# A change to a kernel

A Trainium2 kernel in Tile. Each change is traced through the code before it is run; then its result is given, and at the end why.

## The inputs

From the reference program:

~~~python
D_MODEL = 1024
BATCH = 1
SEQ = 128
DEPTH = 2
DEC_BATCH = 1
DEC_SEQ = 1024
PAST_LEN = 128
GRID_W = 64
HEAD_DIM = 64
NA_WIDTH = D_MODEL // 4
NA_HEADS = NA_WIDTH // HEAD_DIM
NA_WIN_R = 8
NA_WIN_C = 16
MLA_WIDTH = D_MODEL // 2
MLA_V = 64
MLA_HEADS = MLA_WIDTH // MLA_V
MLA_NOPE = 64
MLA_ROPE = 32
MLA_Q_RANK = 3 * D_MODEL // 8
MLA_KV_RANK = D_MODEL // 4
SGU_WIDTH = D_MODEL // 4
SGU_GROUPS = 4
SGU_CHUNK = 128
D_FF = 11 * D_MODEL // 4
CONV_W = 3
ROPE_THETA = 10000.0
EPS = 1e-6
Q_BLOCK = 128
NEG_INF = -1e30
NA_SCALE = HEAD_DIM ** -0.5
MLA_SCALE = (MLA_NOPE + MLA_ROPE) ** -0.5
PROJ_SIZES = (NA_WIDTH, NA_WIDTH, NA_WIDTH, MLA_Q_RANK, MLA_KV_RANK, MLA_ROPE, 2 * SGU_WIDTH)
IN_WIDTH = sum(PROJ_SIZES)
kernel_name = 'hybrid_na_mla_sgu_diffusion_step'
~~~

The reference program's inputs, by name, type and shape:

~~~text
x_prompt: float32 [1, 128, 1024]
x_sample: float32 [1, 1024, 1024]
cache_na_k: float32 [1, 2, 128, 4, 64]
cache_na_v: float32 [1, 2, 128, 4, 64]
cache_mla_ckv: float32 [1, 2, 128, 256]
cache_mla_krope: float32 [1, 2, 128, 32]
c: float32 [1, 1024]
c_ctx: float32 [1024]
w_mod: float32 [2, 1024, 6144]
b_mod: float32 [2, 6144]
g_mix: float32 [2, 1024]
w_in: float32 [2, 1024, 1952]
na_rpb: float32 [2, 4, 15, 31]
g_cq: float32 [2, 384]
w_uq: float32 [2, 384, 768]
g_ckv: float32 [2, 256]
w_ukv: float32 [2, 256, 1024]
g_sgu: float32 [2, 256]
w_sgu: float32 [2, 4, 128, 128]
b_sgu: float32 [2, 4, 128]
w_out: float32 [2, 1024, 1024]
g_ffn: float32 [2, 1024]
w_ffn_in: float32 [2, 1024, 5632]
ffn_conv_w: float32 [2, 3, 5632]
ffn_conv_b: float32 [2, 5632]
w_ffn_out: float32 [2, 2816, 1024]
g_final: float32 [1024]
~~~

## The kernel

This version passes the check below. Parts that the changes do not touch are left out, as marked.

~~~python
from contextlib import ExitStack
import numpy as np
import concourse.bass as bass
import concourse.tile as tile
from concourse import mybir
from concourse._compat import with_exitstack
F32 = mybir.dt.float32
F32R = mybir.dt.float32r
I32 = mybir.dt.int32
BF16 = mybir.dt.bfloat16
AF = mybir.ActivationFunctionType
ALU = mybir.AluOpType
AX = mybir.AxisListType
PSUM = bass.MemoryType.PSUM
DRAM = bass.MemoryType.DRAM
L = 2
D = 1024
T = 1152
G = 384
EPS = 1e-6
NEG = -1e30
NA_SCALE = 0.125
MLA_SCALE = float(np.float32(96.0) ** np.float32(-0.5))
FF = 22
# ... lines 25 to 34 stand in the diff
V_GM, V_GF, V_GCQ, V_GCKV, V_CB, V_CW, V_BM, V_GFIN = 0, 8, 16, 19, 21, 65, 197, 245
NVEC = 253
def wtiles(c):
    n = 8 * CHUNKS[c]
    per = 8 if c == LAST else {2: 8, 3: 6}[CHUNKS[c]]
    return per, n // per
def _sched():
    starts = np.cumsum([0] + CHUNKS).tolist()
    out = [("in", i) for i in range(CHUNKS[0])]
    for c in range(1, len(CHUNKS)):
        n = CHUNKS[c] if c == LAST else 1
        out += [("in", starts[c] + i) for i in range(n)]
        out.append(("out", c - 1, starts[c - 1]))
        out += [("in", starts[c] + i) for i in range(n, CHUNKS[c])]
    out.append(("out", LAST, starts[-2]))
    return out
SCHED = _sched()
class WeightStream:
# ... lines 53 to 58 left out
    def _load(self, j):
        while len(self.loaded) <= j and len(self.loaded) < len(self.e):
            ap, n, kind = self.e[len(self.loaded)]
            raw = self.K.wr.tile([128, 1024], F32, tag="wraw", name="wraw")
            self.K.nc.sync.dma_start(out=raw[:, 0:n], in_=ap)
            self.loaded.append(raw)
# ... lines 65 to 70 left out
            t = self.K.wh.tile([128, 2, 1024], F32R, tag="whl", name="whl")
# ... lines 72 to 107 left out
class Kern:
    def __init__(self, ctx, tc, io):
        self.ctx, self.tc, self.nc, self.io = ctx, tc, tc.nc, io
        P = lambda name, bufs, **kw: ctx.enter_context(tc.tile_pool(name=name, bufs=bufs, **kw))
        self.cp = P("cst", 1)
        self.sp = P("slot", 34)
        self.wr = P("wr", 2)
        self.wh = P("wh", 2)
        self.wm = P("wm", 1)
# ... lines 117 to 121 left out
        self.pS = P("pS", NS, space=PSUM, reuse_waits="tile")
        self.pT = P("pT", 7 - NS, space=PSUM, reuse_waits="tile")
        self.pO = P("pO", 1, space=PSUM, reuse_waits="tile")
    def slot(self, name, dt=F32):
        return self.sp.tile([128, T], dt, tag="s", name=name)
    def tmp(self, name="tmp", dt=F32):
        return self.tmp_p.tile([128, 512], dt, tag="tmp", name=name)
    def sqt(self):
        return self.sq_p.tile([128, G], F32, tag="sq", name="sq")
    def st(self, name):
        return self.st_p.tile([128, 32], F32, tag="st", name=name)
# ... lines 133 to 138 left out
    def mm3(self, ps, wh, wl, xh, xl, n, order=None):
# ... lines 140 to 149 left out
        self.I = c[:, C_I:C_I + 128]
        self.Perm = c[:, C_P:C_P + 128]
        self.cmask = c[:, C_CM:C_CM + 64]
# ... lines 153 to 169 left out
            t = self.ptp.tile([128, 1024], F32, tag="pt", name="sc")
# ... lines 171 to 173 left out
    def mod_tile(self, l, t, conds=(0, 1), raw=None):
        nc = self.nc
        if raw is None:
            raw = self.wm.tile([128, 1024], F32, tag="wm", name="wm")
            nc.sync.dma_start(out=raw, in_=self.io["wmodT"][l, t])
        for c in conds:
            i = nc.vector.scalar_tensor_tensor(
                out=self.junk[:, 0:1024], in0=raw, scalar=1.0, in1=self.sc[c], op0=ALU.mult, op1=ALU.mult,
                accum_out=self.mpart[:, t, c:c + 1])
        return i
    def mod_finish(self, l, c0, c1, conds=(0, 1)):
# ... lines 185 to 207 left out
        for _ in range(3):
# ... lines 209 to 212 left out
    def sq_begin(self, direct):
        self.sumsq, self.direct, self.srcs = self.slot("sumsq"), direct, {}
        self.sqn, self.sqx = 0, None
    def sq_add(self, k, x, g, eng=None):
        nc = self.nc
        cs = slice(g * G, (g + 1) * G)
        sq = lambda o: nc.scalar.activation(out=o, in_=x[:, cs], func=AF.Square)
        if k == 0:
            self.srcs[g] = [self.sumsq[:, cs]]
            sq(self.srcs[g][0])
        elif k in self.direct.get(g, ()):
            if self.sqn % 3 == 0:
                self.sqx = self.slot("sqx")
            o = self.sqx[:, self.sqn % 3 * G:self.sqn % 3 * G + G]
            self.sqn += 1
            sq(o)
            self.srcs[g].append(o)
        else:
            t = self.sqt()
            sq(t)
            (eng or nc.gpsimd).tensor_tensor(out=self.srcs[g][0], in0=self.srcs[g][0], in1=t, op=ALU.add)
    def stats(self, srcs, onecol, ps):
        for j in range(3):
            for i, s in enumerate(srcs):
                self.nc.tensor.matmul(ps[:, j:j + 1], s[:, j * 128:(j + 1) * 128], self.ones[:, onecol:onecol + 1],
                                      start=(i == 0), stop=(i == len(srcs) - 1))
    def bcast(self, ps, y):
        for i in range(3):
            self.nc.tensor.matmul(ps[:, i * 128:(i + 1) * 128], y[:, i:i + 1].to_broadcast([128, 128]),
                                  self.I, start=True, stop=True)
    def rstd(self, srcs, onecol, bank, bcast=True):
        self.stats(srcs, onecol, bank[:, 384:387])
        y = self.rsqrt(bank[:, 384:387], 3)
        if bcast:
            self.bcast(bank, y)
        return bank[:, 0:G] if bcast else (bank, y)
    def sbank(self, name):
        return self.pS.tile([128, 512], F32, tag="S", name=name)
    def bank(self, name):
        return self.pT.tile([128, 512], F32, tag="T", name=name)
    def obank(self, name):
        return self.pO.tile([128, 512], F32, tag="O", name=name)
    def anybank(self, name):
        self.nb += 1
        return self.sbank(name) if self.nb % 2 else self.bank(name)
    def norm_group(self, x, l, a, shc, g, f, R=None):
        nc = self.nc
        R = self.rstd(self.srcs.pop(g), 0, self.obank("R")) if R is None else R
        for k in range(8):
            t = self.tmp("nt")[:, 0:G]
            hi, lo = f.h(k, g), f.l(k, g)
            fused = k in LO_DVE
            if not fused:
                i = nc.vector.tensor_tensor(out=t, in0=x[k][:, g * G:(g + 1) * G], in1=R, op=ALU.mult)
            for c0, c1, cond in self.segs(g):
                o = slice(c0 - g * G, c1 - g * G)
                al, sh = a[:, k, cond:cond + 1], self.m(l, shc, k, cond)
                if fused:
                    nc.vector.scalar_tensor_tensor(out=t[:, o], in0=x[k][:, c0:c1], scalar=al, in1=R[:, o],
                                                   op0=ALU.mult, op1=ALU.mult)
                    nc.scalar.activation(out=hi[:, o], in_=t[:, o], func=AF.Identity, bias=sh)
                    i = nc.vector.scalar_tensor_tensor(out=lo[:, o], in0=t[:, o], scalar=sh, in1=hi[:, o].bitcast(F32),
                                                       op0=ALU.add, op1=ALU.subtract)
                else:
                    nc.scalar.activation(out=t[:, o], in_=t[:, o], func=AF.Identity, bias=sh, scale=al)
# ... lines 278 to 280 left out
    def wx(self, ps, W, f, g, n=8, w=128, w0=0, order=None):
        self.mm3(ps, lambda k: W[0][:, w0 + k * w:w0 + (k + 1) * w], lambda k: W[1][:, w0 + k * w:w0 + (k + 1) * w],
                 lambda k: f.h(k, g), lambda k: f.l(k, g), n, order)
    def xw(self, ps, f, t, W, w, n=8):
# ... lines 285 to 287 left out
    def proj(self, W, f, n=8, w=128, order=(0, 1, 2)):
        for g in order:
            ps = self.bank("pj")[:, 0:G]
            self.wx(ps, W, f, g, n, w)
            yield g, slice(g * G, (g + 1) * G), ps
    def tok_weights(self, kper, w):
        his, los = [], []
        for k0 in range(0, 8, kper):
            n = (min(8, k0 + kper) - k0) * w
            _, raw = self.W.next()
            hi, lo = self.slot("twh", F32R), self.slot("twl", F32R)
            self.hilo(hi[:, 0:n], lo[:, 0:n], raw[:, 0:n], pool=KN["twp"])
            his.append(hi)
            los.append(lo)
        f = lambda a: lambda k: a[k // kper][:, (k % kper) * w:(k % kper + 1) * w]
        return f(his), f(los)
    def mixer(self, l, box):
        f, norm = box.pop()
        odram = self.dp.tile([4, 128, T], F32, name=f"odram{l}")
# ... lines 307 to 319 left out
    def sgu(self, l, f, odram, order, norm):
# ... lines 321 to 357 left out
        for j, g in enumerate(order):
            if j == KN["wj"]:
                W = self.tok_weights(3, 320)
# ... lines 361 to 370 left out
        sm = self.st("sm")
        nc.vector.tensor_scalar(out=sm[:, 0:9], in0=ss[:, 0:9], scalar1=1.0 / 256, scalar2=None, op0=ALU.mult)
        y = self.rsqrt(sm[:, 0:9], 9)
        def mix():
            oc = [self.slot("oc") for _ in range(2)]
            vt = lambda t: vg[t // 3][:, (t % 3) * 256:(t % 3) * 256 + 256]
# ... lines 377 to 396 left out
    def latents(self, l, f):
        nc = self.nc
        raws, sums = [], []
        for n in (3, 2):
            s = self.slot("ssum")
            for i in range(n):
                W, _ = self.W.next()
                r = self.slot("lat")
                for g, cs, ps in self.proj(W, f):
# ... lines 406 to 408 left out
                    else:
                        t = self.tmp("lsq")
                        nc.scalar.activation(out=t[:, 0:G], in_=r[:, cs], func=AF.Square)
                        nc.gpsimd.tensor_tensor(out=s[:, cs], in0=s[:, cs], in1=t[:, 0:G], op=ALU.add)
                raws.append(r)
                if l == 0:
                    self.mod_some(0, KN["ml"])
            sums.append(s)
        return raws[:3], raws[3:], sums
    def lat_norm(self, l, cq, ckv, sums):
        nc, vec = self.nc, self.vec[l]
        for g in range(3):
            cs = slice(g * G, (g + 1) * G)
            for raws, onecol, gcol, bank in ((ckv, 2, V_GCKV, self.obank), (cq, 1, V_GCQ, self.sbank)):
                R = self.rstd([sums[onecol - 1][:, cs]], onecol, bank("R"))
                for k, r in enumerate(raws):
                    nc.vector.scalar_tensor_tensor(out=r[:, cs], in0=r[:, cs], scalar=vec[:, gcol + k:gcol + k + 1],
                                                   in1=R, op0=ALU.mult, op1=ALU.mult)
        for k in range(2):
            nc.sync.dma_start(out=self.io["nckv"][l, k], in_=ckv[k][:, 0:128])
    def emit_T(self, u, i):
        nc = self.nc
        blocks = u["tb"][i]
        n = len(blocks) * 128
        Tt = self.bank("T")
        for b, (s, pc) in enumerate(blocks):
            nc.tensor.transpose(Tt[:, b * 128:(b + 1) * 128], u["P"][s][:, pc:pc + 128], self.I)
        if i % 2 == 0:
            u["pt"] = self.ptp.tile([128, 1024], F32, tag="pt", name="PT")
        PT = u["pt"][:, (i % 2) * 512:(i % 2) * 512 + n]
        (nc.scalar.copy if u["cp"][i] == "A" else nc.vector.tensor_copy)(PT, Tt[:, 0:n])
        u["PT"][i] = PT
    def emit_PV(self, u, i):
        nc = self.nc
        if i == 0:
            u["O"] = self.obank("O")
            u["nop"] = [0, 0]
        PT = u["PT"].pop(i)
        for w, c0, n, o0, grp in u["pv"][i]:
            u["nop"][grp] += 1
            nc.tensor.matmul(u["O"][64 * grp:64 * grp + 64, o0:o0 + n], w, PT[:, c0:c0 + n],
                             start=(u["nop"][grp] == 1), stop=(u["nop"][grp] == u["tot"][grp]))
# ... lines 451 to 499 stand in the diff
        qk = {nm: self.dp.tile([4, 128, T], F32, name=f"{nm}dram{l}") for nm in "qk"}
        for nm in ("q", "k"):
            for i in range(2):
                W, _ = self.W.next()
                H, Lo = self.slot("qkh", F32R), self.slot("qkl", F32R)
                for g, cs, ps in self.proj(W, f):
                    if nm == "k":
                        if g == 0:
                            t = self.tmp("nk")
                            nc.scalar.copy(t[:, 0:128], ps[:, 0:128])
                            nc.sync.dma_start(out=io["nk"][l, i], in_=t[:, 0:128])
                        self.hilo(H[:, cs], Lo[:, cs], ps)
                    else:
                        nc.scalar.mul(H[:, cs], ps, -NA_SCALE)
                        nc.vector.scalar_tensor_tensor(out=Lo[:, cs], in0=ps, scalar=-NA_SCALE, in1=H[:, cs].bitcast(F32),
                                                       op0=ALU.mult, op1=ALU.subtract)
                for p, t in enumerate((H, Lo)):
                    nc.sync.dma_start(out=qk[nm][2 * i + p], in_=t.bitcast(F32))
                if l == 0:
                    self.mod_some(0, KN["mq"])
                if (nm, i) in KN["early"]:
                    for z in KN["early"][nm, i]:
# ... lines 522 to 525 left out
        st = {}
        def head(h):
            i, hh = h // 2, h % 2
            ck = self.tmp("ck")
            nc.scalar.dma_start(out=ck[:, 0:128], in_=io["cak"][l, i])
            rows = slice(64 * hh, 64 * hh + 64)
            QH, QL, KS = self.slot("QH", F32R), self.slot("QL", F32R), self.slot("KS", F32R)
# ... lines 533 to 535 left out
                    nc.scalar.dma_start(out=Q[o, :].bitcast(F32), in_=qk["q"][2 * i + p, rows, :])
            for p, o in enumerate((rows, other)):
                nc.scalar.dma_start(out=KS[o, 128:T].bitcast(F32), in_=qk["k"][2 * i + p, rows, 128:T])
                nc.scalar.dma_start(out=ksv[o, h, :].bitcast(F32), in_=qk["k"][2 * i + p, rows, 0:128])
            nc.scalar.copy(KS[rows, 0:128], ck[rows, 0:128])
            nc.gpsimd.tensor_tensor(out=KS[other, 0:128], in0=ck[rows, 0:128], in1=KS[rows, 0:128].bitcast(F32),
                                    op=ALU.subtract)
            st[h] = (QH, QL, KS)
        def bias(h):
            Tr = self.wm.tile([128, 1024], F32, tag="wm", name="Tr")
            rp = io["rpbp"]
            with self.tc.issue_after(self.last_pool.ins):
              for half in range(2):
                  nc.gpsimd.dma_start(
                    out=Tr[64 * half:64 * half + 64, 0:896].rearrange("p (r c) -> p r c", c=64),
                    in_=bass.AP(tensor=rp.tensor, offset=rp[l, h, 1 - half].offset, ap=[[1, 64], [127, 14], [1, 64]]))
            BE, BI = self.slot("BE"), self.slot("BI")
            for j in range(2):
                ps = self.pT.tile([128, 512], F32, tag="T", name="bp")
                nc.tensor.matmul(ps[:, 0:448], self.Perm, Tr[:, j * 448:(j + 1) * 448], start=True, stop=True)
                nc.vector.tensor_tensor(out=BE[:, j * 448:(j + 1) * 448].rearrange("p (r c) -> p r c", c=64),
                                        in0=ps[:, 0:448].rearrange("p (r c) -> p r c", c=64),
                                        in1=self.cmask.unsqueeze(1).to_broadcast([128, 7, 64]), op=ALU.add)
            nc.gpsimd.memset(BI[:, 0:128], 0.0)
            nc.gpsimd.tensor_tensor(out=BI[:, 128:768].rearrange("p (r c) -> p r c", c=64),
                                    in0=BE[:, 128:768].rearrange("p (r c) -> p r c", c=64),
                                    in1=self.imask.unsqueeze(2).to_broadcast([128, 10, 64]), op=ALU.add)
            st["b", h] = (BE, BI)
        def S(h, j, u, s):
            QH, QL, KS = st[h]
            BE, BI = st["b", h]
# ... lines 567 to 569 left out
            p0, p1 = self.sbank("S"), self.sbank("S")
            base = KS[:, 0:1]
            c0 = 128 + a * 64
            kseg = bass.AP(tensor=KS.tensor, offset=base.offset, ap=[list(KS.ap[0]), [c0, 2], [1, 128]])
# ... lines 574 to 578 left out
            for i, Q in enumerate((QH, QL)):
                nc.tensor.matmul(p1[:, 0:n1], Q[:, qs], KS[:, c0 + 128:c0 + nk * 128], start=(i == 0), stop=(i == 1))
            P = self.slot("P")
            mx = self.st("mx")
            if inner:
                parts = ((p0[:, 0:256], BI[:, 0:256], 0, 256), (p1[:, 0:n1], BI[:, 256:768], 256, n1))
            else:
                b0 = (a - 2 * j + 6) * 64
                parts = ((p0[:, 0:128], BI[:, 0:128], 0, 128), (p0[:, 128:256], BE[:, b0:b0 + 128], 128, 128),
                         (p1[:, 0:n1], BE[:, b0 + 128:b0 + 512], 256, n1))
            for i, (src, b, o, n) in enumerate(parts):
                nc.vector.tensor_tensor_reduce(out=P[:, o:o + n], in0=src, in1=b, op0=ALU.add, op1=ALU.min, scale=1.0,
                                               scalar=(mx[:, i - 1:i] if i else 3e38), accum_out=mx[:, i:i + 1])
            if s == 0:
                u["sm"] = self.st("sm")
            n = 128 + nk * 128
            nc.scalar.activation(out=P[:, 0:n], in_=P[:, 0:n], func=AF.Exp, bias=mx[:, i:i + 1], scale=-1.0,
                                 accum_out=u["sm"][:, s:s + 1])
            u["P"][s] = P
        head(0)
        bias(0)
        Wv = [self.W.next()[0] for _ in range(2)]
        Wv = [lambda k, p=p, Wv=Wv: Wv[k // 4][p][:, k % 4 * 256:k % 4 * 256 + 256] for p in range(2)]
        V = [self.slot("V") for _ in range(3)]
        vt = lambda kt: V[kt // 4][:, (kt % 4) * 256:(kt % 4) * 256 + 256]
        nc.scalar.dma_start(out=vt(0), in_=io["cav"][l])
        for t in range(9):
            ps = self.bank("pva")[:, 0:256]
            self.xw(ps, f, t, Wv, 256)
            nc.scalar.copy(vt(t or 9), ps)
            if l == 0:
                self.mod_some(0, KN["mva"])
            if t == 0:
                nc.sync.dma_start(out=io["nv"][l], in_=vt(9))
        f = Wv = None
        for i in range(2):
            for hh in range(2):
                h = 2 * i + hh
                for p in range(4):
                    ja, jb = 2 * p, 2 * p + 1
                    kv = lambda kt, h=h: vt(kt)[:, h * 64:(h + 1) * 64]
# ... lines 620 to 623 left out
                    tb, pv = [], []
                    for i2 in range(0, 5, 2):
                        tb.append([(s, c) for _, ca, cb in seq[i2:i2 + 2] for s, c in ((0, ca), (1, cb))])
                        pv.append([(kv(kt), 256 * a, 256, 0, a) for a, (kt, _, _) in enumerate(seq[i2:i2 + 2])])
                    if inner:
                        tb[2] += [(0, 128), (1, 640)]
                        pv[2] += [(kv(1 + k0), 256, 128, 0, 1), (kv(k0 + 6), 384, 128, 128, 1)]
                    else:
                        pv[2] = [(pv[2][0][0], 128 * a, 128, 128 * a, a) for a in range(2)]
                    def Sf(u, s, h=h, p=p):
                        S(h, 2 * p + s, u, s)
                    u = {"S": Sf, "tb": tb, "pv": pv, "P": {}, "PT": {}, "cp": CP_NA,
                         "dma": odram[i][64 * hh:64 * hh + 64, 128 + 256 * p:384 + 256 * p]}
                    units.append(u)
        def ctx_half(i):
            ps = self.pT.tile([128, 512], F32, tag="T", name="cS")
            for hh in range(2):
                QH, QL, _ = st[2 * i + hh]
                for j, Q in enumerate((QH, QL)):
                    nc.tensor.matmul(ps[:, hh * 128:hh * 128 + 128], Q[:, 0:128], ksv[:, 2 * i + hh, :],
                                     start=(j == 0), stop=(j == 1))
            self.ctx_softmax(ps, 2, -1.0)
            self.ctx_pv(2, lambda j: vt(9)[:, (2 * i + j) * 64:(2 * i + j + 1) * 64])
            nc.sync.dma_start(out=odram[i][:, 0:128], in_=self.ctx_o[:, 0:128])
        def drop(h):
            st.pop(h)
            st.pop(("b", h))
        fn = {"h1": lambda: head(1), "h2": lambda: head(2), "h3": lambda: head(3), "b1": lambda: bias(1),
              "b2": lambda: bias(2), "b3": lambda: bias(3), "c0": lambda: ctx_half(0), "c1": lambda: ctx_half(1),
# ... lines 653 to 659 stand in the diff
        mx = self.st("cmx")
        v = lambda a: a.rearrange("p (h x) -> p h x", x=128)
        nc.vector.tensor_reduce(out=mx[:, 0:n], in_=v(ps[:, 0:w]), axis=AX.X, op=ALU.max if scale > 0 else ALU.min)
        P = self.slot("cP")
        nc.vector.tensor_tensor(out=v(P[:, 0:w]), in0=v(ps[:, 0:w]),
                                in1=mx[:, 0:n].unsqueeze(2).to_broadcast([128, n, 128]), op=ALU.subtract)
        nc.scalar.activation(out=P[:, 0:w], in_=P[:, 0:w], func=AF.Exp, scale=scale)
        sm = self.st("csm")
        nc.vector.tensor_reduce(out=sm[:, 0:n], in_=v(P[:, 0:w]), axis=AX.X, op=ALU.add)
        nc.vector.reciprocal(sm[:, 8:8 + n], sm[:, 0:n])
        self.cP, self.crr = P, sm[:, 8:8 + n]
    def ctx_pv(self, n, V):
        nc = self.nc
        P, rr = self.cP, self.crr
        w = n * 128
        Tt = self.bank("T")
        for j in range(n):
            nc.tensor.transpose(Tt[:, j * 128:j * 128 + 128], P[:, j * 128:j * 128 + 128], self.I)
        PT = self.tmp("cPT")
        nc.scalar.copy(PT[:, 0:w], Tt[:, 0:w])
        O = self.obank("cO")
        at = lambda j, o: O[64 * (j % 2):64 * (j % 2) + 64, o + (j // 2) * 128:o + (j // 2) * 128 + 128]
        for j in range(n):
            nc.tensor.matmul(at(j, 0), V(j), PT[:, j * 128:j * 128 + 128], start=True, stop=True)
        for j in range(n):
            nc.tensor.matmul(at(j, 256), rr[:, j:j + 1].to_broadcast([128, 64]), self.I, start=True, stop=True)
        c = self.ctx_o = self.tmp("co")
        nc.scalar.copy(c[:, 0:w // 2], O[:, 256:256 + w // 2])
        nc.vector.tensor_tensor(out=c[:, 0:w // 2], in0=O[:, 0:w // 2], in1=c[:, 0:w // 2], op=ALU.mult)
    def mla(self, l, cq, ckv):
# ... lines 690 to 694 left out
        def split_kv():
            C1 = m["C1"] = self.slot("C1")
            kvh = [self.slot("kvh", F32R) for _ in range(2)]
            kvl = [self.slot("kvl", F32R) for _ in range(2)]
            m["kvf"] = Wide(kvh, kvl)
            cc = self.tmp("cckv")
            nc.scalar.dma_start(out=cc[:, 0:256], in_=io["cckv"][l])
            for k in range(2):
                self.hilo(kvh[k][:, 0:128], kvl[k][:, 0:128], cc[:, k * 128:(k + 1) * 128], pool=True)
                nc.scalar.copy(C1[:, k * 128:(k + 1) * 128], ckv[k][:, 0:128])
                self.hilo(kvh[k][:, 128:T], kvl[k][:, 128:T], ckv[k][:, 128:T], pool=KN["kvp"][k])
                ckv[k] = None
        def split_q():
            qh = [self.slot("cqh", F32R) for _ in range(3)]
            ql = [self.slot("cql", F32R) for _ in range(3)]
            m["qf"] = Wide(qh, ql)
            for k in range(3):
                self.hilo(qh[k], ql[k], cq[k], pool=KN["qp"][k])
                cq[k] = None
        def rope_copy():
            kk = m["kk"] = self.slot("kk")
            nc.gpsimd.tensor_copy(kk.rearrange("p (t a b) -> p t a b", a=4, b=32),
                                  self.krtok.unsqueeze(2).to_broadcast([128, 9, 4, 32]))
        def rope_k():
            kk = m.pop("kk")
            kH = m["kH"] = [self.slot("kH", F32R) for _ in range(2)]
            kL = m["kL"] = [self.slot("kL", F32R) for _ in range(2)]
            ckr = self.tmp("ckr")
# ... lines 723 to 726 left out
            for t0 in range(0, 9, 4):
                n = min(4, 9 - t0)
                Tt = self.bank("krT")
                for t in range(t0, t0 + n):
                    o = (t - t0) * 128
                    nc.tensor.transpose(Tt[:, o:o + 128], kk[:, t * 128:t * 128 + 128], self.I)
# ... lines 733 to 736 left out
                o = slice(t0 * 128 + a, (t0 + n) * 128)
                for i in range(2):
                    r = krow[i]
                    self.hilo(kH[i][r, o], kL[i][r, o], Tt[r, a:n * 128])
# ... lines 741 to 748 stand in the diff
                                 stop=(k == 1))
            nc.vector.tensor_copy(C1[:, 256:768], ps)
# ... lines 751 to 757 stand in the diff
        return d
    def mla_run(self, l, m):
        nc, io = self.nc, self.io
        lo, hi = slice(0, 64), slice(64, 128)
        krow = (hi, lo)
        nrow = (lo, hi)
        C1, C2, kvf, qf, kH, kL, vt = m["C1"], self.slot("C2"), m["kvf"], m["qf"], m["kH"], m["kL"], m["vt"]
# ... lines 765 to 774 left out
        def kprep(pr):
            W, raw = self.W.next()
            ps = self.pT.tile([128, 512], F32, tag="T", name="ko")
            for k in range(2):
                nc.tensor.matmul(ps[:, 0:128], raw[:, k * 128:(k + 1) * 128], ckown[:, k, :], start=(k == 0), stop=(k == 1))
            for hh in range(2):
                j = (2 * pr + hh) % 4
                nc.scalar.copy(kown[nrow[hh], j, :], ps[nrow[hh], 0:128])
# ... lines 783 to 785 left out
            for g, cs, ps in self.proj(W, kvf, n=2):
                self.hilo(kH[0][lo, cs], kL[0][lo, cs], ps[lo])
                nc.scalar.copy(k1[hi, cs], ps[hi])
        def kprep1(pr):
            k1 = kraw.pop(pr)
            self.hilo(kH[1][hi, :], kL[1][hi, :], k1[hi, :], pool=True)
        def qprep(h):
            W, _ = self.W.next()
            QH, QL = self.slot("mqh", F32R), self.slot("mql", F32R)
            for g, cs, ps in self.proj(W, qf, n=3):
                t = self.tmp("mq")
                r, nr = krow[h % 2], nrow[h % 2]
                nc.vector.tensor_tensor(out=t[r, 0:G], in0=ps[r], in1=tab[r, cs], op=ALU.mult)
                nc.scalar.mul(t[nr, 0:G], ps[nr], -1.0)
                self.hilo(QH[:, cs], QL[:, cs], t[:, 0:G], pool=True)
                if g == 0:
# ... lines 802 to 809 stand in the diff
            P = self.slot("P")
            mx = self.st("mx")
            for b in range(3):
                o = self.sbank("S")[:, 0:G]
                cs = slice(b * G, (b + 1) * G)
                nc.tensor.matmul(o, QH[:, q0], kh[:, cs], start=True, stop=False)
                nc.tensor.matmul(o, QH[:, q0], kl[:, cs], start=False, stop=False)
                nc.tensor.matmul(o, QL[:, q0], kh[:, cs], start=False, stop=True)
# ... lines 818 to 826 stand in the diff
            for j in range(4):
                nc.tensor.matmul(ps[:, j * 128:j * 128 + 128], qown[:, j, :], kown[:, j, :], start=True, stop=True)
            self.ctx_softmax(ps, 4, -MLA_SCALE)
            self.ctx_pv(4, lambda j: vown[:, (half * 4 + j) * 64:(half * 4 + j + 1) * 64])
            for j in range(2):
                nc.scalar.copy(ob[half * 2 + j][:, 0:128], self.ctx_o[:, j * 128:(j + 1) * 128])
        units = []
        for h in range(8):
            for p in range(4):
                tb, pv = [], []
                for k0 in range(0, 8, 2):
                    tb.append([(s, kt * 128) for kt in (k0, k0 + 1) for s in range(2)])
                    pv.append([(k0 + a, 256 * a, 256, 0, a) for a in range(2)])
                tb.append([(s, 1024) for s in range(2)])
                pv.append([(8, 128 * a, 128, 128 * a, a) for a in range(2)])
                u = {"S": lambda u, s, h=h, p=p: S(h, 2 * p + s, u, s), "tb": tb, "pv": pv, "P": {}, "PT": {},
                     "cp": CP_MLA, "h": h, "p": p}
                units.append(u)
        def pre(h):
            if h % 2 == 0:
                ob[h // 2] = self.slot("ob")
                kprep(h // 2)
            else:
                kprep1(h // 2)
            qprep(h)
        def first(u):
# ... lines 853 to 859 stand in the diff
        for h in range(7):
# ... lines 861 to 867 stand in the diff
        nc, io = self.nc, self.io
        o = [None] * 8
        for i in range(2):
            o[i] = self.slot("oar")
# ... lines 872 to 882 left out
        for i in range(4):
            ob[i] = None
        x = []
        for k in range(8):
            t = self.slot("x")
            nc.scalar.dma_start(out=t, in_=(io["xT"][k] if l == 0 else self.xdram[k]))
            x.append(t)
        self.sq_begin({2: (5, 6, 7)})
        of = Wide(oh, ol)
        def blk(m, W, g):
            p = self.anybank("wo")[:, 0:G]
            self.wx(p, W, of, g, order=order)
            self.resid(x[m], p, l, 2, m, g)
            self.sq_add(m, x[m], g)
            while todo and todo[0][0] <= m and todo[0][1] <= g:
                todo.pop(0)[2]()
        todo = []
        for m in range(6):
            W, _ = self.W.next()
            for g in range(3):
                blk(m, W, g)
        W6, W7 = self.W.next()[0], self.W.next()[0]
        f = Feat(self)
        for g in range(3):
            blk(6, W6, g)
            blk(7, W7, g)
            todo.append((6, g + 1, lambda g=g: self.norm_group(x, l, self.a2[l], 3, g, f)))
        todo.pop(0)[2]()
        return x, [f]
    def resid(self, x, ps, l, chunk, m, g):
        for c0, c1, cond in self.segs(g):
            self.nc.vector.scalar_tensor_tensor(out=x[:, c0:c1], in0=ps[:, c0 - g * G:c1 - g * G],
                                                scalar=self.m(l, chunk, m, cond), in1=x[:, c0:c1],
                                                op0=ALU.mult, op1=ALU.add)
    def conv(self, l, ps, prev, ft, acc, g):
# ... lines 918 to 920 left out
        nc.scalar.activation(out=acc[:, c:c + G], in_=ps[:, 0:G], func=AF.Identity, scale=w(1),
                             bias=vec[:, V_CB + ft:V_CB + ft + 1])
        def tap(i, p, s, d, n):
            nc.vector.scalar_tensor_tensor(out=acc[:, d:d + n], in0=p[:, s:s + n], scalar=w(i), in1=acc[:, d:d + n],
                                           op0=ALU.mult, op1=ALU.add)
# ... lines 926 to 928 left out
        if g:
            tap(0, prev, G - 1, c, 1)
            tap(2, ps, 0, c - 1, 1)
    def ffn(self, l, x, box):
        nc = self.nc
        f = box.pop()
# ... lines 935 to 938 left out
        for op in SCHED:
            if op[0] == "in":
# ... lines 941 to 944 left out
                for j, g in todo:
                    ft = i + FF * j
                    if g == 0:
                        Ws[j], _ = self.W.next()
                        accs[j] = self.slot("acc")
                    ps = self.bank("f") if j else self.sbank("f")
# ... lines 951 to 955 left out
                nc.gpsimd.tensor_tensor(out=ga, in0=ga, in1=va, op=ALU.mult)
# ... lines 957 to 959 left out
                if l + 1 < L:
                  with self.tc.issue_after(self.last_norm.ins):
                    while mt < 48 and mt * 22 < 48 * (i + 1):
# ... lines 963 to 969 left out
            per, _ = wtiles(ci)
            af = Wide(*zip(*[acts.pop(f0 + k) for k in range(n)]))
# ... lines 972 to 977 left out
            if ci < LAST:
                for m in range(8):
                    if (m + 1) * n > len(Ws) * per:
                        Ws.append(self.W.next()[0])
                    for g in range(3):
                        blk(m, g, Ws)
            else:
                f = None
                Ws = [self.W.next()[0] for _ in range(wtiles(ci)[1])]
                out = Feat(self)
                self.sq_begin({2: (5, 6, 7)})
                def fin(g):
                    if l + 1 < L:
                        self.norm_group(x, l + 1, self.a1[l + 1], 0, g, out)
                    else:
                        self.final_group(x, g)
                for g in range(3):
                    for m in range(8):
                        blk(m, g, Ws)
                        self.sq_add(m, x[m], g)
                        if g and m == 1:
                            fin(g - 1)
                fin(2)
                if l + 1 < L:
                    for m in range(8):
                        nc.sync.dma_start(out=self.xdram[m], in_=x[m])
            af = None
        return [(out, None)]
    def final_group(self, x, g):
        nc = self.nc
        R = self.rstd(self.srcs.pop(g), 0, self.obank("R"))
        cs = slice(g * G, (g + 1) * G)
        for k in range(8):
# ... lines 1011 to 1013 left out
            nc.vector.scalar_tensor_tensor(out=t, in0=x[k][:, cs], scalar=self.vec[0][:, V_GFIN + k:V_GFIN + k + 1],
                                           in1=R, op0=ALU.mult, op1=ALU.mult)
            nc.sync.dma_start(out=self.io["yT"][k, :, cs], in_=t)
    def weights(self):
# ... lines 1018 to 1021 left out
        for l in range(L):
            f = io["win_f"][l]
            e += [(f[0], 1024, "hl"), (f[1], 1024, "hl")]
            for k0 in range(0, 8, 3):
                n = (min(8, k0 + 3) - k0) * 320
                e.append((io["win_v"][l, :, k0 * 320:k0 * 320 + n], n, "raw"))
            e += [(f[i], 1024, "hl") for i in range(2, 11)]
            for k0 in range(0, 8, 4):
                e.append((io["win_va"][l, :, k0 * 256:k0 * 256 + 1024], 1024, "hl"))
            for h in range(8):
                if h == 0:
                    e.append((io["wv"][l], 1024, "hl"))
                if h % 2 == 0:
                    e.append((io["wk"][l, h // 2], 256, "hl"))
                e.append((io["wuq"][l, h], 384, "hl"))
            e += [(io["wo"][l, m], 1024, "hl") for m in range(8)]
            off = l * 22 * 128 * 1024
            for op in SCHED:
# ... lines 1040 to 1044 left out
                for _ in range(nt):
# ... lines 1046 to 1050 left out
        for _ in range(n):
# ... lines 1052 to 1058 left out
    def run(self):
        nc, io = self.nc, self.io
        self.nb = 0
# ... lines 1062 to 1067 left out
        self.sc = [self.ptp.tile([128, 1024], F32, tag="pt", name="sc") for _ in range(2)]
# ... lines 1069 to 1111 left out
        R = {1: R1[:, 0:G]}
        load_x(2)
        load_x(0)
        pt = self.obank("pmT")
# ... lines 1116 to 1150 left out
def _rope_tables():
# ... lines 1152 to 1156 left out
    C = np.concatenate([cr, cr, cc, cc], 1).astype(np.float32)
    S = np.concatenate([-sr, sr, -sc, sc], 1).astype(np.float32)
# ... lines 1159 to 1165 left out
def _layout(a):
    d = {}
    xcat = np.concatenate([a["x_prompt"][0], a["x_sample"][0]], 0)
    d["xT"] = xcat.T.reshape(8, 128, T)
# ... lines 1170 to 1179 left out
    for l in range(L):
        w = a["w_in"][l]
        qa, ka, va, cq, ckv, kr, u, v = [w[:, o[i]:o[i + 1]] for i in range(8)]
        f = np.concatenate([u, cq, ckv, qa, ka], 1)
        wf.append(np.stack([_ktiles(f[:, i * 128:(i + 1) * 128]).reshape(128, 1024) for i in range(11)]))
        wv.append(_ktiles(np.concatenate([v, kr, kr[:, _SWAP]], 1)).reshape(128, 2560))
        wva.append(_ktiles(va).reshape(128, 2048))
    d["win_f"], d["win_v"], d["win_va"] = np.stack(wf), np.stack(wv), np.stack(wva)
    wuq, wk, wvv, wo, wfi, wfo = [], [], [], [], [], []
    for l in range(L):
        q = a["w_uq"][l].reshape(384, 8, 96)
        qn, qr = q[:, :, :64], q[:, :, 64:]
        wuq.append(np.stack([_ktiles(np.concatenate(
            [qn[:, h], qr[:, h], qr[:, h][:, _SWAP]] if h % 2 == 0 else [qr[:, h], qr[:, h][:, _SWAP], qn[:, h]],
            1)).reshape(128, 384) for h in range(8)]))
        kv = a["w_ukv"][l].reshape(256, 8, 128)
        wk.append(np.stack([_ktiles(kv[:, 2 * p:2 * p + 2, 0:64].reshape(256, 128)).reshape(128, 256)
                            for p in range(4)]))
        wvv.append(_ktiles(kv[:, :, 64:].reshape(256, 512)).reshape(128, 1024))
        wo.append(np.stack([_ktiles(a["w_out"][l][:, m * 128:(m + 1) * 128]).reshape(128, 1024) for m in range(8)]))
        wfi.append(np.stack([_ktiles(a["w_ffn_in"][l][:, m * 128:(m + 1) * 128]).reshape(128, 1024)
# ... lines 1201 to 1203 left out
        for ci, n in enumerate(CHUNKS):
            per, nt = wtiles(ci)
            c = w[i:i + n].transpose(1, 2, 0, 3).reshape(128, nt, per * 128)
            parts.append(c.transpose(1, 0, 2).ravel())
            i += n
        wfo.append(np.concatenate(parts))
    d["wuq"], d["wk"], d["wv"], d["wo"], d["wfi"] = map(np.stack, (wuq, wk, wvv, wo, wfi))
    d["wfo"] = np.stack(wfo)
    d["cak"] = a["cache_na_k"][0].transpose(0, 2, 3, 1).reshape(L, 2, 128, 128)
    d["cav"] = a["cache_na_v"][0].reshape(L, 128, 256)
    d["cckv"] = a["cache_mla_ckv"][0].transpose(0, 2, 1).reshape(L, 2, 128, 128).transpose(0, 2, 1, 3).reshape(L, 128, 256)
    kr = a["cache_mla_krope"][0].transpose(0, 2, 1)
    d["ckr"] = np.concatenate([kr, kr, kr, kr], 1)
    d["rpbp"] = np.pad(a["na_rpb"], ((0, 0), (0, 0), (0, 0), (48, 48)))
    d["wsT"] = a["w_sgu"].transpose(0, 3, 1, 2).reshape(L, 128, 512)
    d["bs"] = a["b_sgu"]
    d["gsgu"] = a["g_sgu"]
    cst = np.zeros((128, NCST), np.float32)
    cst[:, C_I:C_I + 128] = np.eye(128)
    p = np.arange(128)
    cst[p, C_P + (p // 64) * 64 + 63 - p % 64] = -1
# ... lines 1225 to 1229 left out
    ri = np.arange(10)
    up = (p // 64)[:, None]
    cst[:, C_IM:C_IM + 10] = np.where((ri[None] >= up) & (ri[None] < up + 8), 0, -NEG)
    cst[:, C_ON:C_ON + 4] = [1 / 1024, 1 / 384, 1 / 256, 0]
    d["cst"] = cst
    C, S = _rope_tables()
    tq = np.zeros((128, T), np.float32)
    for r in (0, 64):
        tq[r:r + 32, 0:128] = -1
        tq[r:r + 32, 128:] = -C.T
        tq[r + 32:r + 64, 128:] = -S.T
    d["tabq"] = tq
    d["tabk"] = np.concatenate([C, S], 1).reshape(8, 128, 64).transpose(1, 0, 2).reshape(128, 512)
    return {k: np.ascontiguousarray(v, dtype=np.float32) for k, v in d.items()}
_OUTS = {"yT": (8, 128, T), "nk": (L, 2, 128, 128), "nv": (L, 128, 256), "nckv": (L, 2, 128, 128), "nkr": (L, 128, 32)}
def kernel(**inputs):
# ... lines 1246 to 1255 left out
    y = r["yT"].reshape(1024, T).T
# ... lines 1257 to 1265 left out
~~~

## The check

Each version is built for the chip and then run in the instruction-level simulator with its race detector on. The run must end, and the outputs must be finite and agree with the reference within bounds. A version can fail by a data race, a semaphore race, a deadlock, NaN or inf, wrong values, a read of memory that it has not written, or a refusal by the build. The simulator fills memory that was never written with NaN and refuses most reads of bytes that still belong to an earlier tile. Tile gives a tile its slot at its first write; tiles of one tag take their slots in the order in which the code first writes them, while other ready work may be reordered; a deadlock over slots is found when the kernel is built.

## Change 1, to the kernel above

~~~diff
--- before.py
+++ after.py
@@ -25,10 +25,10 @@
 CHUNKS = [2, 2, 3, 3, 3, 3, 3, 3]
 LAST = len(CHUNKS) - 1
 AHEAD = 1
-KN = dict(twp=False, wj=2, vj=(0, 0, 9), rk=1, sd={}, wk=4, ri=0, se=lambda nc, k, n: nc.gpsimd if k == 4 else nc.vector, xat=3, mv=[1] * 9, ml=2, mq=2, mva=1, early={}, kvp=(1, 1), qp=(1, 1, 1),
+KN = dict(mn=((0, 512, 0), (512, 1152, 0)), lag=(1, 1), twp=False, wj=2, vj=(0, 0, 9), rk=1, sd={}, wk=4, ri=0, se=lambda nc, k, n: nc.gpsimd if k == 4 else nc.vector, xat=3, mv=[1] * 9, ml=2, mq=2, mva=1, early={}, kvp=(1, 1), qp=(1, 1, 1),
           after={0: "h1 b1", 1: "kv", 2: "q", 4: "h2 b2", 7: "c0 d0 d1", 8: "h3 b3 kk", 9: "kr", 12: "v", 14: "begin", 15: "c1"})
 LO_DVE = (0, 2, 4, 6)
-CP_NA, CP_MLA = "AVA", "AAAAA"
+CP_NA, CP_MLA = "AVA", "AAAVA"
 C_I, C_P, C_CM, C_IM, C_ON = 0, 128, 256, 320, 330
 NCST = 334
 NS = 3
@@ -451,49 +451,54 @@
     def emit_fin(self, u):
         nc = self.nc
         O = u["O"]
+        c = self.tmp("cb")
+        if "sm" not in u:
+            nc.scalar.copy(c[0:64, 0:256], O[64:128, 0:256])
+            nc.vector.tensor_tensor(out=u["dst"], in0=O[0:64, 0:256], in1=c[0:64, 0:256], op=ALU.add)
+            return
         r = self.st("rr")
         nc.vector.reciprocal(r[:, 0:2], u["sm"][:, 0:2])
         for s in range(2):
             nc.tensor.matmul(O[64 * s:64 * s + 64, 256:384], r[:, s:s + 1].to_broadcast([128, 64]), self.I,
                              start=True, stop=True)
-        c = self.tmp("cb")
         nc.scalar.copy(c[0:64, 0:256], O[64:128, 0:256])
         nc.vector.tensor_tensor(out=c[0:64, 0:256], in0=O[0:64, 0:256], in1=c[0:64, 0:256], op=ALU.add)
-        d = u.get("dst")
-        d = c[0:64, 256:512] if d is None else d
+        d = c[0:64, 256:512]
         for s in range(2):
             cs = slice(s * 128, s * 128 + 128)
             nc.vector.tensor_tensor(out=d[:, cs], in0=c[0:64, cs], in1=O[64 * s:64 * s + 64, 256:384], op=ALU.mult)
-        if "dma" in u:
-            nc.sync.dma_start(out=u["dma"], in_=d)
-    def run_units(self, units):
-        prev = None
-        for u in units + [None]:
-            nb = len(prev["tb"]) if prev else 0
+        nc.sync.dma_start(out=u["dma"], in_=d)
+    def run_units(self, units, lag):
+        halves = [(u, s) for u in units for s in range(2)]
+        def scores(n):
+            for _ in range(n):
+                if halves:
+                    u, s = halves.pop(0)
+                    if s == 0:
+                        if u.get("pre"):
+                            u["pre"]()
+                        u["tot"] = [0, 0]
+                        for b in u["pv"]:
+                            for *_, grp in b:
+                                u["tot"][grp] += 1
+                    u["S"](u, s)
+        scores(3 + lag)
+        for u in units:
+            nb = len(u["tb"])
             done_t = done_pv = 0
-            def step(upto):
-                nonlocal done_t, done_pv
+            for upto in (nb // 2, nb):
                 while done_pv < upto:
                     while done_t < min(done_pv + 4, nb):
-                        self.emit_T(prev, done_t)
+                        self.emit_T(u, done_t)
                         done_t += 1
-                    self.emit_PV(prev, done_pv)
+                    self.emit_PV(u, done_pv)
                     done_pv += 1
-            if u:
-                u["tot"] = [0, 0]
-                for b in u["pv"]:
-                    for *_, grp in b:
-                        u["tot"][grp] += 1
-                u["S"](u, 0)
-            step(nb // 2)
-            if u:
-                u["S"](u, 1)
-            step(nb)
-            if prev:
-                self.emit_fin(prev)
-                for fn in prev.get("after", ()):
-                    fn()
-            prev = u
+                if upto < nb:
+                    scores(1)
+            self.emit_fin(u)
+            for fn in u.get("after", ()):
+                fn()
+            scores(1)
     def na(self, l, f, odram, mla):
         nc, io = self.nc, self.io
         units = []
@@ -653,7 +658,7 @@
               "d0": lambda: drop(0), "d1": lambda: drop(1), **mla, "begin": mla["begin"]}
         for i, a in KN["after"].items():
             units[i]["after"] = [fn[z] for z in a.split()]
-        self.run_units(units)
+        self.run_units(units, KN["lag"][0])
     def ctx_softmax(self, ps, n, scale):
         nc = self.nc
         w = n * 128
@@ -741,8 +746,8 @@
         def vprep():
             C1 = m["C1"]
             W, raw = self.W.next()
-            Vt = [self.slot("mV") for _ in range(5)]
-            vt = m["vt"] = lambda kt: Vt[kt // 2][:, (kt % 2) * 512:(kt % 2) * 512 + 512]
+            Vt = [self.slot("mV") for _ in range(4)]
+            vt = m["vt"] = lambda kt, h: Vt[(kt * 8 + h) // 18][:, (kt * 8 + h) % 18 * 64:(kt * 8 + h) % 18 * 64 + 64]
             ps = self.bank("vo")
             for k in range(2):
                 nc.tensor.matmul(ps, C1[:, k * 128:(k + 1) * 128], raw[:, k * 512:(k + 1) * 512], start=(k == 0),
@@ -751,7 +756,12 @@
             for t in range(9):
                 ps = self.bank("mv")
                 self.xw(ps, m["kvf"], t, [lambda k, w=w: w[:, k * 512:(k + 1) * 512] for w in W], 512, 2)
-                nc.scalar.copy(vt(t), ps)
+                h0 = 0
+                while h0 < 8:
+                    n = min(8 - h0, 18 - (t * 8 + h0) % 18)
+                    o = (t * 8 + h0) % 18 * 64
+                    nc.scalar.copy(Vt[(t * 8 + h0) // 18][:, o:o + n * 64], ps[:, h0 * 64:(h0 + n) * 64])
+                    h0 += n
         def begin():
             d["go"] = self.mla_run(l, m)
         d = {"kk": rope_copy, "kv": split_kv, "q": split_q, "kr": rope_k, "v": vprep, "begin": begin}
@@ -802,8 +812,6 @@
                     nc.gpsimd.tensor_copy(qown[:, h % 4, :], t[:, 0:128])
             qs[h] = (QH, QL)
         def S(h, j, u, s):
-            if s == 0 and u.get("pre"):
-                u["pre"]()
             QH, QL = qs[h]
             kh, kl = kH[h % 2], kL[h % 2]
             q0 = slice(128 + 128 * j, 256 + 128 * j)
@@ -818,9 +826,11 @@
                 nc.vector.tensor_tensor_reduce(out=P[:, cs], in0=o, in1=self.zero.to_broadcast([128, G]),
                                                op0=ALU.add, op1=ALU.min, scale=MLA_SCALE,
                                                scalar=(mx[:, b - 1:b] if b else 3e38), accum_out=mx[:, b:b + 1])
-            if s == 0:
-                u["sm"] = self.st("sm")
-            nc.scalar.activation(out=P, in_=P, func=AF.Exp, bias=mx[:, 2:3], scale=-1.0, accum_out=u["sm"][:, s:s + 1])
+            nc.scalar.activation(out=P, in_=P, func=AF.Exp, bias=mx[:, 2:3], scale=-1.0, accum_out=mx[:, 3:4])
+            nc.vector.reciprocal(mx[:, 4:5], mx[:, 3:4])
+            for c0, c1, e in KN["mn"]:
+                (nc.gpsimd if e else nc.vector).tensor_scalar(out=P[:, c0:c1], in0=P[:, c0:c1], scalar1=mx[:, 4:5],
+                                                              scalar2=None, op0=ALU.mult)
             u["P"][s] = P
         def ctx_att(half):
             ps = self.pT.tile([128, 512], F32, tag="T", name="cS")
@@ -853,7 +863,7 @@
             h, p = u["h"], u["p"]
             if p == 0 and h % 4 == 3:
                 ctx_att(h // 4)
-            u["pv"] = [[(vt(kt)[:, h * 64:(h + 1) * 64], *a) for kt, *a in b] for b in u["pv"]]
+            u["pv"] = [[(vt(kt, h), *a) for kt, *a in b] for b in u["pv"]]
             u["dst"] = ob[h // 2][64 * (h % 2):64 * (h % 2) + 64, 128 + 256 * p:384 + 256 * p]
         for u in units:
             u["pre"] = lambda u=u: first(u)
@@ -861,7 +871,7 @@
             units[4 * h + AHEAD]["after"] = [lambda h=h: pre(h + 1)]
         pre(0)
         def go():
-            self.run_units(units)
+            self.run_units(units, KN["lag"][1])
             return ob
         return go
     def out_proj(self, l, ob, odram):
~~~

### Trace

1. The hunks in order.
 - `KN` gains `mn` (two column ranges, engine flag 0) and `lag=(1, 1)`. `CP_MLA` becomes "AAAVA".
 - `emit_fin` takes `c = self.tmp("cb")` first. Without "sm" it adds the two halves of O straight into `u["dst"]`.
 - `run_units` becomes a queue of halves: `scores(3 + lag)` first, then one half in the middle of a unit and one at its end. It touches tags "s" (P), "S", "T", "pt", "O", "tmp" and "st".
 - `na` passes `lag`.
 - `vprep` uses four mV slots with an 18-block index, and its copies are split.
 - MLA `S` loses the `pre` call, which moves into `scores`. It normalises P in place through `mx[:, 3:5]`.
 - `first` and `go` follow the new names.

2. The mV index. A slot is [128, 1152], which is 18 blocks of 64, and 4·18 = 72 = 9·8 pairs (kt, h).
 - t=0: index 0, n = min(8, 18) = 8, columns 0:512 of Vt[0].
 - t=2: index 16, n = min(8, 2) = 2, columns 1024:1152 of Vt[0]. Then h0=2, index 18, n=6, columns 0:384 of Vt[1].
 - t=8: index 64, 64 % 18 = 10, n=8, columns 640:1152 of Vt[3].
 
 `vt(8, 7)` is index 71, slot 3, columns 1088:1152, written by that last trip. Every block read has a writer and stays in bounds.

3. The in-place normalisation. Exp writes all of P with its sum in `mx[:, 3:4]`. The reciprocal then fills column 4, and the two ranges 0:512 and 512:1152 cover 1152 columns. `mx` is 32 wide and columns 0 to 2 hold the running minima. The flag is 0 in both ranges, so VectorE works from SBUF to SBUF with a [P,1] scalar, a legal operand. The producer is ScalarE for column 3 and VectorE for column 4. The VectorE page of the Trainium skill warns that a same-engine read-after-write needs a semaphore; these are tracked tile accesses, and the scheduling layer emits the waits. This closes.

4. `emit_fin` without "sm". MLA no longer sets `u["sm"]`, while NA still does, so MLA takes the short path. Does O hold both groups in full? Group a receives four 256-column products and one 128-column product at 128·a, and `tot` counts five per group. For columns 0:256, O[0:64] + O[64:128] sums kt 0 to 7 for both query halves, plus kt 8 once per half. The VectorE add has one PSUM input and one SBUF input, within the PSUM page's limit of one PSUM tensor. Values are sound.

5. Order of halves with lag 1. `scores(4)` emits halves 0 to 3. In unit 0 the middle call emits half 4 and the end call half 5. In unit i the middle emits half 2i+4, the first half of unit i+2, and the end emits half 2i+5. So `pre` of unit i+2 now runs in the middle of unit i.

6. Are the prepared operands there in time? `pre(h + 1)` runs in the "after" of unit 4h+1. Unit 4(h+1) has its first half emitted in the middle of unit 4h+2, which is later. At that "after", the second half of unit 4h+3 is not yet scored. `pre(h+1)` rewrites kH of the other parity, so head h's keys survive. `qown` for heads 0 to 3 is filled by unit 9's "after", and head 4 overwrites at unit 13's "after". In NA, head 1 is prepared after unit 0 and first scored in the middle of unit 2; heads 2 and 3 follow after units 4 and 8, used at 6 and 10. All are written first.

7. Slots of tag "s". One more P tile can be live than before, since the scores run further ahead. In MLA the mV saving of one offsets that. In NA it is one more of 34; the lines that allocate several NA and latent slots are left out, so that total cannot be formed.

8. What else does the moved `pre` carry? `first` has `if p == 0 and h % 4 == 3: ctx_att(h // 4)`, which calls `ctx_pv`, and there `O = self.obank("cO")`. The pool is `self.pO = P("pO", 1, ...)`: one buffer. For h=3, p=0 this is unit 12, half 24, so 2i+4 = 24 gives i = 10, the middle of unit 10. With nb = 5, nb // 2 = 2, so `emit_PV` has run for i = 0 and 1: unit 10's `u["O"]` is already allocated and written. Three further PV steps and `emit_fin` are still to come in code order. In the removed loop, `u["S"](u, 0)`, and with it `pre`, came before `step(nb // 2)`, so the previous unit's O had not been taken yet. That protection went with the hunk.

9. Does reordering rescue it? cO's first matmul needs the only "O" slot, so it waits for the release of unit 10's O, which depends on all its accessors: the remaining PV matmuls and `emit_fin`'s reads. The remaining PV matmuls need T banks and PT tiles. The "cT" transposes come after unit 10's transposes in tag "T", so those PV steps may go ahead. Pending cO matmuls alone therefore do not close a cycle.

10. The "tmp" tag is next. `ctx_pv` writes `c = self.ctx_o = self.tmp("co")` first by `nc.scalar.copy(c[:, 0:w // 2], O[:, 256:256 + w // 2])`, a read of cO. Unit 10's `emit_fin` comes later in code and first writes its `cb` by `nc.scalar.copy(c[0:64, 0:256], O[64:128, 0:256])`. Both are tag "tmp", whose tiles are first written in code order, so cb waits for co. Then co waits for the cO matmuls, cO waits for the release of unit 10's O, and that release waits for the copy into cb and the add after it. The cycle is closed: cb → co → cO → release of O → cb. The number of tmp buffers does not matter, since the order of first writes alone holds cb back.

11. The same meeting recurs for h=7: unit 28, half 56, the middle of unit 26. The NA `ctx_half` calls run in "after", past `emit_fin`, so they do not meet it.

12. Weighing. The V index, the normalisation and the operand order hold. The one-buffer "O" pool asked for a second tile while the first is half accumulated, tied to the tag order of "tmp", is a cycle on every schedule and is met when slots are allocated at build. The NA slot count is only a possible second cause of the same kind. The forecast is a deadlock over slots.

Verdict before the run: it deadlocks (chance of passing: 5 in 100).

### Result

The version deadlocked.

~~~text
DeadlockException: Deadlock detected!
Tile wm_8427 (needed by I-8428, InstDMACopy from kernel.py::178) is waiting for a slot of tag 'wm' (without tag= or offset=, a tile's tag is its name) of pool 'wm' (bufs=1); all of that tag's slots are held by wm_8423.
Tile wraw_5420 (needed by I-5421, InstDMACopy from kernel.py::63) is waiting for a slot of tag 'wraw' (without tag= or offset=, a tile's tag is its name) of pool 'wr' (bufs=2); all of that tag's slots are held by wraw_4538, wraw_5377.
Tile whl_5417 (needed by I-5418, InstTensorCopy from kernel.py::134) is waiting for a slot of tag 'whl' (without tag= or offset=, a tile's tag is its name) of pool 'wh' (bufs=2); all of that tag's slots are held by whl_4938, whl_5374.
Tile cO_5068 (needed by I-5069, InstMatmult from kernel.py::688) is waiting for a slot of tag 'O' of pool 'pO' (bufs=1); all of that tag's slots are held by O_5038.
Tile PT_5165 (needed by I-5166, InstTensorCopy from kernel.py::439) is waiting for a slot of tag 'pt' of pool 'pt' (bufs=2); all of that tag's slots are held by PT_5138, PT_5151.
Tile T_5240 (needed by I-5241, InstMatmult from kernel.py::435) is waiting for a slot of tag 'T' (without tag= or offset=, a tile's tag is its name) of pool 'pT' (bufs=4); all of that tag's slots are held by T_5162, T_5220, T_5227, T_5233.
If the tiles on a line above must be live at the same time, raise bufs= for their tag or give some of them another tag.
  line 1263, in kernel: with tile.TileContext(nc) as tc:
~~~

## Trying a fix

Steps 8 and 10 found it. cO_5068, the context output's first matmul, waits for the single "O" slot held by O_5038, while that tile's `emit_fin` waits behind `co` in tag "tmp". `ctx_att` must run where no score unit's O is open.

~~~diff
--- before.py
+++ after.py
@@ -862,6 +862,4 @@
         def first(u):
             h, p = u["h"], u["p"]
-            if p == 0 and h % 4 == 3:
-                ctx_att(h // 4)
             u["pv"] = [[(vt(kt, h), *a) for kt, *a in b] for b in u["pv"]]
             u["dst"] = ob[h // 2][64 * (h % 2):64 * (h % 2) + 64, 128 + 256 * p:384 + 256 * p]
@@ -870,4 +868,6 @@
         for h in range(7):
             units[4 * h + AHEAD]["after"] = [lambda h=h: pre(h + 1)]
+        for half in range(2):
+            units[16 * half + 10]["after"] = [lambda half=half: ctx_att(half)]
         pre(0)
         def go():
~~~

After units 10 and 26, `emit_fin` has already been emitted, so cO follows a closed O. Heads 3 and 7 are prepared after units 9 and 25, and `qown` is overwritten only after unit 13. Neither chosen unit has another "after" entry. Three P tiles ahead plus cP make four slots of tag "s". The left-out allocations and a later slot shortage are the remaining risk; passing is likely. Chance of passing: 86 in 100.

The patched version passed the check.

The run confirms that the build no longer deadlocks and the outputs agree; the patched version was not run on a chip. The patch cures the fault: both `ctx_att` calls now stand after `emit_fin`, and the rest of the change stays. It gives up placing the context attention in a unit's middle. The same edit moves the second call to unit 26, but no run tested the two moves apart. The try's "must run where no score unit's O is open" is stricter than the rule: by steps 9 and 10 the open O blocks only because its last readers wait for `cb`, which stands behind `co` in tag "tmp". No further place in the printed code shows the slip.

## Why change 1 failed

The stated rules decide: a slot is given at first write, and first writes within a tag keep code order. A one-buffer tag therefore needs the first tile's last reader free of anything that the second tile's readers must do first.

Before the change, `u["S"](u, 0)`, and with it `pre`, ran before `step(nb // 2)` first wrote the previous unit's O, and after the `emit_fin` of the unit before that.

On a chip. The build stops while the instructions are being ordered, so no program exists and nothing reaches a chip.

The trace in hindsight. Step 8 decided it and step 10 closed the cycle; both hold.

Step 9 is false in a name: "cT" is not printed, and `ctx_pv` uses `self.bank("T")`. The conclusion that those PV steps can proceed stands.

Step 10's tmp link fits the message but is not named in it. Step 7's slot doubt rested on left-out lines; no 's' line is printed among the waits, and the patched version passed with the pool as it was. Step 11's second meeting, unit 28 in the middle of unit 26, was not tested alone; the patched version moves that call past unit 26's `emit_fin`.

To carry over. When a software pipeline's lookahead is deepened, check what else rides on the moved call: when a helper that takes a tile of a one-buffer tag lands, in code order, between another tile's first write there and its last reader, that last reader must not wait for anything that needs the helper's tile. The order of first writes in a second tag that both use can make such a wait.
